# A change to a kernel

A Trainium2 kernel in raw Bass. Each change is traced through the code before it is run; then its result is given, and at the end why.

## The inputs

From the reference program:

~~~python
D_MODEL = 1024
BATCH = 1
SEQ = 256
DEPTH = 1
CHUNK = 64
N_MEM = 256
EPS = 1e-6
ROPE_THETA = 10000.0
RET_HEADS = 4
RET_DK = 64
RET_DV = 128
SWA_HEADS = 4
SWA_KV_HEADS = 2
SWA_DH = 64
SWA_WINDOW = 128
SWA_WIN_CHUNKS = SWA_WINDOW // CHUNK
MEM_HEADS = 4
MEM_DH = 64
N_EXPERTS = 32
TOP_K = 4
D_EXPERT = D_MODEL
SWIGLU_LIMIT = 7.0
SWIGLU_ALPHA = 1.702
MOE_BLOCK = 256
RET_QK_W = RET_HEADS * RET_DK
RET_V_W = RET_HEADS * RET_DV
SWA_Q_W = SWA_HEADS * SWA_DH
SWA_KV_W = SWA_KV_HEADS * SWA_DH
MEM_Q_W = MEM_HEADS * MEM_DH
MEM_KV_W = 2 * MEM_HEADS * MEM_DH
MIX_WIDTH = RET_V_W + SWA_Q_W + MEM_Q_W
IN_SPLITS = (RET_QK_W, RET_QK_W, RET_V_W, RET_V_W, SWA_Q_W, SWA_KV_W, SWA_KV_W, MEM_Q_W)
IN_WIDTH = RET_QK_W * 2 + RET_V_W * 2 + SWA_Q_W + SWA_KV_W * 2 + MEM_Q_W
kernel_name = "hybrid_retention_swa_memory_moe_block"
_drawn_inputs = setup_inputs
def setup_inputs(seed: int = 0) -> dict:
    key = jax.random.key(seed)
    ks = jax.random.split(key, 24)
    f32 = jnp.float32
    nrm = lambda k, shape, s: jax.random.normal(k, shape, f32) * s
    gain = lambda k, shape: 1.0 + 0.02 * jax.random.normal(k, shape, f32)
    x = jax.random.normal(ks[0], (BATCH, SEQ, D_MODEL), f32)
    mem = jax.random.normal(ks[1], (BATCH, N_MEM, D_MODEL), f32)
    offsets = jax.random.randint(ks[2], (BATCH, 1), 0, 64, dtype=jnp.int32) * CHUNK
    positions = (offsets + jnp.arange(SEQ, dtype=jnp.int32)[None, :]).astype(jnp.int32)
    return {
        "x": x,
        "mem": mem,
        "positions": positions,
        "g_mix": gain(ks[3], (DEPTH, D_MODEL)),
        "g_mem": gain(ks[4], (DEPTH, D_MODEL)),
        "w_in": nrm(ks[5], (DEPTH, D_MODEL, IN_WIDTH), D_MODEL ** -0.5),
        "w_mem_kv": nrm(ks[6], (DEPTH, D_MODEL, MEM_KV_W), D_MODEL ** -0.5),
        "swa_q_gain": gain(ks[7], (DEPTH, SWA_DH)),
        "swa_k_gain": gain(ks[8], (DEPTH, SWA_DH)),
        "swa_sinks": nrm(ks[9], (DEPTH, SWA_HEADS), 0.5),
        "mem_q_gain": gain(ks[10], (DEPTH, MEM_DH)),
        "mem_k_gain": gain(ks[11], (DEPTH, MEM_DH)),
        "w_out": nrm(ks[12], (DEPTH, MIX_WIDTH, D_MODEL), MIX_WIDTH ** -0.5),
        "g_ffn": gain(ks[13], (DEPTH, D_MODEL)),
        "w_router": nrm(ks[14], (DEPTH, D_MODEL, N_EXPERTS), D_MODEL ** -0.5),
        "b_router": nrm(ks[15], (DEPTH, N_EXPERTS), 0.01),
        "w_up": nrm(ks[16], (DEPTH, N_EXPERTS, D_MODEL, 2 * D_EXPERT), D_MODEL ** -0.5),
        "b_up": nrm(ks[17], (DEPTH, N_EXPERTS, 2 * D_EXPERT), 0.01),
        "w_down": nrm(ks[18], (DEPTH, N_EXPERTS, D_EXPERT, D_MODEL), D_EXPERT ** -0.5),
        "b_down": nrm(ks[19], (DEPTH, N_EXPERTS, D_MODEL), 0.01),
    }
def setup_inputs(seed=0):
    import zlib
    import numpy as np
    out = dict(_drawn_inputs(seed))
    spreads = {}
    factors = {'g_mem': 7.977,
     'swa_q_gain': 19.191,
     'swa_k_gain': 27.685,
     'swa_sinks': 8.0,
     'mem_q_gain': 6.196,
     'mem_k_gain': 5.577,
     'b_up': 36.727,
     'b_down': 42.49,
     'g_ffn': 4.505,
     'b_router': 7.242}
    for name, (base, spread) in spreads.items():
        noise = np.random.default_rng([zlib.crc32(name.encode()), seed]).standard_normal(out[name].shape)
        drawn = base * np.exp(spread * noise) if base else spread * noise
        out[name] = __import__('jax').numpy.asarray(drawn.astype(out[name].dtype))
    for name, factor in factors.items():
        out[name] = (out[name] * factor).astype(out[name].dtype)
    return out
~~~

## The kernel

This version passes the check below. Parts that the changes do not touch are left out, as marked.

~~~python
from contextlib import ExitStack
import numpy as np
import concourse.bass as bass
from concourse import mybir
P = 128
CHUNK = 64
EPS = 1e-6
ROPE_THETA = 10000.0
RET_HEADS, RET_DV = 4, 128
SWA_HEADS, SWA_KV_HEADS = 4, 2
MEM_HEADS = 4
DH = 64
# ... lines 13 to 19 left out
SLOTS = 64
RING = 12
SLOT_COLS = 4096
# ... lines 23 to 35 left out
CONST_COLS = 0
# ... lines 37 to 39 left out
KEPT_CONSTS, EARLY_CONSTS = CONST_AT["row"][1], CONST_AT["before"][1]
# ... lines 41 to 46 left out
def shape_constants(n_experts):
# ... lines 48 to 68 left out
    pair = np.arange(18) % (n_experts // 2)
    put("row", p[:, None] % n_experts - 2.0 * pair[None, :])
    return c
def layer_kernel(nc, x, mem, x_turned, mem_turned, positions, w_mq, w_in, w_mem_kv, small_params, w_out_rows, w_router, w_moe, b_up,
                 b_down, constants, out):
    _, S, D = x.shape
    E = w_router.shape[2]
    F = b_up.shape[2] // 2
    TILES = S // P
    KD = D // P
    KF = F // P
    PAIRS = E // 2
    BLOCKS = S // SLOTS
    N = 512
# ... lines 83 to 89 stand in the diff
    DOWN_BANKS, TURN_BANKS, BACK_BANK = (0, 2), (0, 1), 2
    RESULT_BANKS = (4, 5, 6, 7)
    assert (S, D, F, E) == (256, 1024, 1024, P // 4) and mem.shape[1] == S
    MIX_CHUNKS = 8
    UP_CHUNKS = KD
    DOWN_CHUNKS = KF // 2
# ... lines 96 to 105 stand in the diff
        def sem(name):
            return ctx.enter_context(nc.semaphore(name))
        psum = ctx.enter_context(nc.psum_tensor("psum", [P, 8, N], F32))
        everything = sb("everything", [P, RING * SLOT_COLS + 7896])
# ... lines 110 to 118 left out
        def taken(slot, *widths):
            at, parts = slot * SLOT_COLS, []
# ... lines 121 to 131 left out
        place = tiles(carve(TILES * (BLOCKS * E + 2)))
# ... lines 133 to 136 left out
        back = tiles(carve(TILES * P))
        expert_start = at[0]
        XT_cols, actT_cols, Y, sig = carve(KD * P), carve(KF * P), carve(D), carve(N)
# ... lines 140 to 156 left out
        ones, before, small, late_const = borrowed(Y, P, P, 224, CONST_COLS - EARLY_CONSTS)
# ... lines 158 to 165 left out
        memP, mqT, mkT, sqT, mk = taken(4, 2048, 512, 512, 512, 512)
        memT_cols, mv, decay = taken(5, KD * S, 512, RET_HEADS * 3 * P)
        rv, retP_cols, rqk, rkT = taken(6, 1024, RET_HEADS * 3 * P, 1024, 512)
# ... lines 169 to 174 left out
        retP, decay = (a.rearrange("p (h n) -> p h n", h=RET_HEADS) for a in (retP_cols, decay))
        rqT = mq.rearrange("p (g n) -> p g n", g=2)
        rkT, sqT, mqT, mkT = (a.rearrange("p (g n) -> p g n", g=2) for a in (rkT, sqT, mqT, mkT))
# ... lines 178 to 183 left out
        mk, mv, rv, rqk, sv, sqk, rg, mq = (tiles(a) for a in (mk, mv, rv, rqk, sv, sqk, rg, mq))
        skT = tmpB[:, 768:1024]
# ... lines 186 to 189 left out
        slots = [ring[:, s, :] for s in range(RING)]
        two_slots = [ring[:, s:s + 2, :].rearrange("p s c -> p (s c)") for s in range(0, RING, 2)]
# ... lines 192 to 218 left out
        ones_ready = sem("ones_ready")
# ... lines 220 to 222 left out
        xT_in, memT_in = [sem(f"xT_in{i}") for i in range(len(FIRST_PIECES) - 1)], sem("memT_in")
        swa_w_in = [sem(f"swa_w_in{i}") for i in range(len(FIRST_PIECES) - 1)]
        bup_in, bdown_in, out_written = sem("bup_in"), sem("bdown_in"), sem("out_written")
        w_mq_in, w_mem_in = sem("w_mq_in"), sem("w_mem_in")
# ... lines 227 to 233 stand in the diff
        dve_step, pool_step = sem("dve_step"), sem("pool_step")
# ... lines 235 to 245 left out
        rg_done, rg_sig, rg_ready = sem("rg_done"), sem("rg_sig"), sem("rg_ready")
        turnedA, turnsA_ready = sem("turnedA"), sem("turnsA_ready")
        turnedB, turnsB_ready = sem("turnedB"), sem("turnsB_ready")
        mem_scored, mem_max_ready, mem_exp, memP_ready = (
            sem("mem_scored"), sem("mem_max_ready"), sem("mem_exp"), sem("memP_ready"))
        swa_scored, swa_max_ready, swa_exp, swaP_ready = (
            sem("swa_scored"), sem("swa_max_ready"), sem("swa_exp"), sem("swaP_ready"))
        ret_scored, retP_ready = sem("ret_scored"), sem("retP_ready")
        memP_turned, memPT_ready = sem("memP_turned"), sem("memPT_ready")
        swaP_turned, swaPT_ready = sem("swaP_turned"), sem("swaPT_ready")
        mem_read, swa_read, ret_read = sem("mem_read"), sem("swa_read"), sem("ret_read")
# ... lines 257 to 259 left out
        mixed, x2_ready = sem("mixed"), sem("x2_ready")
# ... lines 261 to 267 left out
        biased, gathered, xt_ready = sem("biased"), sem("gathered"), sem("xt_ready")
# ... lines 269 to 275 left out
        y_half = sem("y_half")
        down_half, y_ready, combined, y_added = sem("down_half"), sem("y_ready"), sem("combined"), sem("y_added")
# ... lines 278 to 280 left out
        def overflowing(eng):
            eng.wait_ge(count_ready, 1)
            return eng.value_load(count_i[0:1, 0:1], min_val=0, max_val=S) > SLOTS
# ... lines 284 to 290 left out
        def _(sp):
# ... lines 292 to 311 left out
            def two_chunks(idx):
                return w_moe[bass.ds(idx, 1)].rearrange("o r c -> (o r) c")
            def chunk(n):
                return w_moe[n // 2, :, n % 2 * SLOT_COLS:(n % 2 + 1) * SLOT_COLS]
            def first_chunk(j):
                sp.dma_start(slots[j], chunk(j)).then_inc(two_in[j // 2], 16)
            sp.wait_ge(slot_used, 3)
# ... lines 319 to 322 left out
            for j in range(1, 4):
                sp.wait_ge(slot_used, 3 + j)
                first_chunk(j)
            sp.wait_ge(memP_turned, MEM_HEADS)
# ... lines 327 to 329 left out
            sp.wait_ge(ret_read, TILES)
            first_chunk(6)
            sp.wait_ge(swa_read, 1)
            first_chunk(7)
            sp.wait_ge(ret_turned, TILES)
# ... lines 335 to 375 stand in the diff
                    wait_used(q, j)
                    src = chunk(q * PAIR_CHUNKS + j)
                    if j == PAIR_CHUNKS - 2:
                        arrived = two_in[j // 2], tenth_half_in
                    elif j == PAIR_CHUNKS - 1:
                        arrived = quarters_in
                    else:
                        arrived = (odd_in if j % 2 else two_in)[j // 2],
                    size = SLOT_COLS // len(arrived)
                    for k, done in enumerate(arrived):
                        part = slice(k * size, (k + 1) * size)
                        sp.dma_start(slots[j][:, part], src[:, part]).then_inc(done, 16)
            def store_result():
                for n in range(2):
                    for t in range(TILES):
                        sp.wait_ge(y_added, 2 * n + t + 1)
# ... lines 392 to 398 stand in the diff
            with sp.If(overflowing(sp)):
                further_blocks(sp, lambda r, p: pair(r + PAIRS, p))
                store_result()
            with sp.Else():
# ... lines 403 to 405 left out
        def _(pool):
# ... lines 407 to 411 left out
            nc.gpsimd.memset(ones, 1.0).then_inc(ones_ready, 1)
            step(nc.gpsimd.memset(minus_half, -0.5))
            def root(name, summed, done, ss, rs, width):
                n = ss.shape[1]
                pool.wait_ge(summed, done)
# ... lines 417 to 435 left out
        def _(act):
# ... lines 437 to 546 left out
            for t in range(TILES):
                square_half(2 + t)
                act.wait_ge(top_ready, t + 1)
                nc.scalar.activation(powers[:, t], logits[:, t], ACT.Exp, bias=top_neg[:, t:t + 1])
                nc.scalar.activation(top_g[:, t], top_v[:, t, 0:TOP_K], ACT.Exp, bias=top_neg[:, t:t + 1],
                                     accum_out=top_sum[:, t:t + 1]).then_inc(top_exp, 1)
# ... lines 553 to 559 stand in the diff
                    if i == 0:
                        act.wait_ge(gated_turned, q + 1)
                        nc.scalar.activation(back, psum[:, BACK_BANK, 0:256].rearrange("p (t n) -> p t n", t=TILES), ACT.Copy
                                             ).then_inc(back_ready, 1)
                    elif bdown:
                        act.wait_ge(act_ready, 2 * q + 2)
                        act.dma_start(Y[0:E, :], b_down[0]).then_inc(bdown_in, 16)
                    act.wait_ge(act_turned, 2 * q + (i + 1))
                    nc.scalar.activation(actT[:, 4 * i:4 * i + 4],
                                         psum[:, TURN_BANKS[i]].rearrange("p (k s) -> p k s", k=4), ACT.Copy
                                         ).then_inc(actT_ready, 1)
                for n in range(2):
                    if n == 0:
                        act.wait_ge(down_half, q + 1)
                        if bdown:
# ... lines 575 to 589 stand in the diff
        def _(dve):
# ... lines 591 to 599 left out
            for i, k in enumerate(reversed(range(KD))):
                if i in FIRST_PIECES:
                    dve.wait_ge(xT_in[FIRST_PIECES.index(i)], 16)
# ... lines 603 to 682 left out
            def gate(t):
                dve.wait_ge(rg_sig, t + 1)
                V.scalar_tensor_tensor(out=rg[:, t], in0=psum[:, 3 + t], scalar=rs_x[:, t:t + 1], in1=rg[:, t],
                                       op0=ALU.mult, op1=ALU.mult).then_inc(rg_ready, 1)
            for h in range(MEM_HEADS):
                dve.wait_ge(mem_scored, h + 1)
# ... lines 689 to 692 left out
            for h in range(MEM_HEADS):
                dve.wait_ge(mem_exp, 2 * h + 2)
# ... lines 695 to 698 left out
            gate(0)
# ... lines 700 to 706 stand in the diff
                V.tensor_reduce(swa_max[:, 2 * h:2 * h + 1], swaP[:, h, 0:P], AX_X, ALU.max)
# ... lines 708 to 710 left out
            dve.wait_ge(decay_ready, RET_HEADS)
            for h in range(RET_HEADS):
                if h == 2:
                    gate(1)
                dve.wait_ge(ret_scored, h + 1)
                V.scalar_tensor_tensor(out=retP[:, h], in0=psum[:, RET_BANKS[h], 0:3 * P], scalar=SCALE,
                                       in1=decay[:, h], op0=ALU.mult, op1=ALU.mult).then_inc(retP_ready, 1)
# ... lines 718 to 824 left out
            def pair(q, p, first=False):
                if not first:
                    for i in range(2):
                        take_gathered(q, i)
                build_sel(q + 1)
                if not first:
                    dve.wait_ge(back_ready, q)
                build_gated(q, p)
                for i in range(2):
                    dve.wait_ge(up_done, 4 * q + (2 * i + 1))
                    V.tensor_scalar(glu, psum[:, i], LIMIT, None, ALU.min).then_inc(glu_ready, 1)
                    dve.wait_ge(up_done, 4 * q + (2 * i + 2))
                    V.tensor_scalar(lin, psum[:, 2 + i], LIMIT, -LIMIT, ALU.min, ALU.max).then_inc(up_read, 1)
                    dve.wait_ge(up_read, 2 * q + (i + 1))
                    V.scalar_tensor_tensor(out=lin, in0=lin, scalar=1.0, in1=glu, op0=ALU.add, op1=ALU.mult
                                           ).then_inc(lin1_ready, 1)
                    dve.wait_ge(lin1_ready, 2 * q + (i + 1))
                    dve.wait_ge(sig_ready, 2 * q + (i + 1))
                    V.tensor_tensor(sig, lin, sig, ALU.mult).then_inc(act_ready, 1)
                    if i == 0:
                        dve.wait_ge(act_ready, 2 * q + 1)
                        dve.wait_ge(biased, q + 1)
                        build_whose(p + 1)
            def add_result(done):
                for c in range(4):
                    n, t = c // 2, c % 2
                    dve.wait_ge(combined, done - 3 + c)
                    part = xy[:, t, n * N:(n + 1) * N]
                    V.tensor_tensor(part, psum[:, RESULT_BANKS[c]], part, ALU.add).then_inc(y_added, 1)
# ... lines 854 to 859 left out
            with dve.Else():
                add_result(4 * PAIRS)
        @block.tensor
        def _(pe):
# ... lines 864 to 869 stand in the diff
                pe.wait_ge(hT_ready, i + 1)
# ... lines 871 to 902 left out
            def turn_heads(src, b, groups, done):
# ... lines 904 to 907 left out
                mm.then_inc(done, 1)
# ... lines 909 to 916 left out
            turn_heads(lambda t, g: sqk[:, t, 256:384], 1, 1, turnedA)
# ... lines 918 to 929 stand in the diff
            pe.wait_ge(rqk_ready, 2)
# ... lines 931 to 956 stand in the diff
                for b in range(2):
                    for t in range(TILES):
# ... lines 959 to 976 stand in the diff
                for b in range(2):
                    for r in range(2):
                        h = 2 * g + r
                        mm = pe.matmul(psum[r * DH:(r + 1) * DH, 3, g * 256:(g + 1) * 256], mv[:, b, h * DH:(h + 1) * DH],
# ... lines 981 to 988 left out
            for g in range(2):
                pe.wait_ge(swaPT_ready, 2 * g + 2)
                for c, (t, b) in enumerate(((0, 0), (1, 0), (1, 1))):
                    for r in range(2):
                        h = 2 * g + r
                        first = g * 256 + t * P
# ... lines 995 to 997 left out
            def mix(c, steps):
                n, t = c // 2, c % 2
                for i in steps:
                    k = (6, 7, 4, 5, 0, 1, 2, 3)[i]
                    if i == 4 and n == 0:
# ... lines 1003 to 1008 stand in the diff
# ... lines 1009 to 1013 left out
                for k in range(4):
                    first = (4 * i + k) * P
# ... lines 1016 to 1019 left out
                    if k == 0 and c in (1, 3):
                        mm.then_inc(slot_used, 1)
# ... lines 1022 to 1034 left out
            def count(t):
                pe.wait_ge(chosen_ready, t + 1)
                here = psum[:, ROUTE_BANKS[t], 64:64 + E]
                mm = pe.matmul(here, before, chosen[:, t], start=True, stop=t == 0)
# ... lines 1039 to 1045 stand in the diff
            mix(0, range(2))
# ... lines 1047 to 1071 left out
            def bias(p, banks, start=False):
                for n in banks:
                    rows = slice(n * E, (n + 1) * E)
                    mm = pe.matmul(psum[:, n], whose[rows, :], bup_rows[rows, :], start=start, stop=False,
                                   skip_group_check=True)
                return mm
# ... lines 1078 to 1108 left out
            def combine(q, cs=range(4), start=False):
                pe.wait_ge(back_ready, q + 1)
                for c in cs:
                    n, t = c // 2, c % 2
                    pe.wait_ge(y_ready, 2 * q + (n + 1))
                    pe.matmul(psum[:, RESULT_BANKS[c]], back[:, t], Y[:, n * N:(n + 1) * N], start=start, stop=False,
                              skip_group_check=True).then_inc(combined, 1)
            def combine_bdown(cs):
                pe.wait_ge(gatesT_ready, 1)
                pe.wait_ge(bdown_in, 16)
                for c in cs:
                    n, t = c // 2, c % 2
                    mm = pe.matmul(psum[:, RESULT_BANKS[c]], gatesT[0:E, t], Y[0:E, n * N:(n + 1) * N], start=False, stop=False,
                                   skip_group_check=True)
                if c == 3:
                    mm.then_inc(bdown_used, 1)
            def turn_act(q, i):
                pe.wait_ge(act_ready, 2 * q + (i + 1))
# ... lines 1127 to 1152 stand in the diff
                        pe.wait_ge(xt_ready, 1)
# ... lines 1154 to 1179 stand in the diff
                        k = 2 * (j % half) + i
                        for part in range(2):
# ... lines 1182 to 1200 stand in the diff
                pe.wait_ge(back_ready, q + 1)
                for i in range(DOWN_CHUNKS):
                    if i == 1:
                        turn_act(q, 1)
                    if i % 2 == 0:
# ... lines 1206 to 1220 stand in the diff
                                mm = pe.matmul(psum[r:r + SLOTS, DOWN_BANKS[n]], actT[:, 2 * i + k, r:r + SLOTS],
                                               slot[:, column:column + N],
                                               start=i == 0 and k == 0, stop=last and k == 1)
                                if i + k + n + e == 0:
                                    mm.then_inc(slot_used, 1)
# ... lines 1226 to 1258 stand in the diff
    w = w.reshape(e // 2, 2, f // (2 * P), 2, P, 2, n // 2).transpose(0, 2, 4, 5, 3, 1, 6)
    return w.reshape(e // 2, f // (2 * P), P, 4 * n)
# ... lines 1261 to 1293 left out
~~~

## The check

Each version is built for the chip and then run in the instruction-level simulator with its race detector on. The run must end, and the outputs must be finite and agree with the reference within bounds. A version can fail by a data race, a semaphore race, a deadlock, NaN or inf, wrong values, a read of memory that it has not written, or a refusal by the build. The simulator fills memory that was never written with NaN and refuses most reads of bytes that still belong to an earlier tile.

## Change 1, to the kernel above

~~~diff
--- before.py
+++ after.py
@@ -83,7 +83,7 @@
     MQ_BANKS = RV_BANKS = RET_O_BANKS = (2, 7)
     MIXED_BANKS = (0, 1, 3, 4)
     HEAD_BANKS = (5, 6, 0, 1)
-    RET_BANKS = (3, 2, 7, 4)
+    RET_BANKS = (2, 7, 3, 4)
     H2_BANKS, H2_LAST = (2, 7, 5, 6), 3
     ROUTE_BANKS = (2, 5)
     FIRST_GATHER_BANKS, GATHER_BANKS = (6, 7), (1, 3)
@@ -96,10 +96,14 @@
     PAIR_CHUNKS = UP_CHUNKS + DOWN_CHUNKS
     TWOS = PAIR_CHUNKS // 2
     assert RING == PAIR_CHUNKS
-    HALVED, SINGLES = 3, 10
-    TWO_LOADS = [int(sum(3 if j < HALVED else 2 if j < SINGLES else 1.5 for j in (2 * d, 2 * d + 1))) for d in range(TWOS)]
-    FIRST_PIECES = (0, 1, 2, 4, KD)
+    FIRST_ORDER = (0, 1, 4, 5, 2, 3, 6, 7, 8, 9, 10, 11)
+    SECOND_PIECES = {0: (0, 1, 2, 4), 1: (0, 2, 4), 4: (0, 2, 4), 5: (0, 2, 4)}
+    SINGLES, LATE_SLOT = 10, 10
+    TWO_LOADS = [int(sum(1 + (j == LATE_SLOT) + (len(SECOND_PIECES[j]) - 1 if j in SECOND_PIECES else 1 if j < SINGLES else 0.5)
+                         for j in (2 * d, 2 * d + 1))) for d in range(TWOS)]
+    FIRST_PIECES = (0, 1, 2, 4, 6, KD)
     GAIN_COLS = 3 * KD
+    FILLING = 8
     with ExitStack() as ctx:
         def sb(name, shape, dt=F32):
             return ctx.enter_context(nc.sbuf_tensor(name, shape, dt))
@@ -227,7 +231,7 @@
         w_group_in, w_out_in = [sem(f"w_group_in{n}") for n in range(3)], [sem(f"w_out_in{n}") for n in range(2)]
         two_in = [sem(f"two_in{d}") for d in range(TWOS)]
         odd_in = [sem(f"odd_in{j}") for j in (1, 3, 5, 7, 9)]
-        eleventh_in, tenth_half_in = sem("eleventh_in"), sem("tenth_half_in")
+        tenth_half_in = sem("tenth_half_in")
         quarters_in = [sem(f"quarter_in{i}") for i in range(4)]
         half_used = sem("half_used")
         slot_used = sem("slot_used")
@@ -335,41 +339,57 @@
             first_chunk(8)
             sp.wait_ge(slot_used, MIX_CHUNKS - 1)
             first_chunk(9)
-            sp.wait_ge(slot_used, MIX_CHUNKS)
-            first_chunk(10)
+            for i, part in enumerate((slice(SLOT_COLS // 2, SLOT_COLS), slice(0, SLOT_COLS // 2))):
+                if i == 0:
+                    sp.wait_ge(half_used, 1)
+                else:
+                    sp.wait_ge(mixed, 2 * TILES)
+                sp.dma_start(slots[LATE_SLOT][:, part], chunk(LATE_SLOT)[:, part]).then_inc(two_in[LATE_SLOT // 2], 16)
             sp.wait_ge(routed, TILES)
             first_chunk(11)
             def wait_used(q, j):
                 sp.wait_ge(slot_used, q * PAIR_CHUNKS + (MIX_CHUNKS - PAIR_CHUNKS + j + 1))
+            def credit(d):
+                for arrived in (odd_in[d],) if d < TWOS - 1 else (tenth_half_in, *quarters_in):
+                    sp.sem_inc(arrived, 16)
             def second_pair():
-                for j in range(HALVED):
-                    for i in range(2):
-                        if i == 0:
-                            sp.wait_ge(half_used, j + 1)
+                halves = 1
+                for place, j in enumerate(FIRST_ORDER[:SINGLES]):
+                    pieces = SECOND_PIECES.get(j, (0, 4))
+                    for c0, c1 in zip(pieces, pieces[1:]):
+                        if c1 < 4:
+                            halves += 1
+                            sp.wait_ge(half_used, halves)
                         else:
-                            wait_used(1, j)
-                        part = slice(i * SLOT_COLS // 2, (i + 1) * SLOT_COLS // 2)
+                            wait_used(1, place)
+                        part = slice(c0 * SLOT_COLS // 4, c1 * SLOT_COLS // 4)
                         sp.dma_start(slots[j][:, part], chunk(PAIR_CHUNKS + j)[:, part]).then_inc(two_in[j // 2], 16)
-                for j in range(HALVED, SINGLES):
-                    wait_used(1, j)
-                    sp.dma_start(slots[j], chunk(PAIR_CHUNKS + j)).then_inc(two_in[j // 2], 16)
                 for d in range(SINGLES // 2, TWOS):
                     wait_used(1, 2 * d + 1)
                     sp.dma_start(two_slots[d], two_chunks(TWOS + d)).then_inc(two_in[d], 16)
-                sp.sem_inc(eleventh_in, 16)
-            def pair(q, p):
                 for d in range(TWOS):
-                    wait_used(q, 2 * d + 1)
-                    sp.dma_start(two_slots[d], two_chunks(p * TWOS + d)).then_inc(two_in[d], 16)
-                sp.sem_inc(eleventh_in, 16)
+                    credit(d)
+            def pair(q, p, single=0):
+                for d in range(TWOS):
+                    if d < single:
+                        for i, done in enumerate((two_in[d], odd_in[d])):
+                            wait_used(q, 2 * d + i)
+                            sp.dma_start(slots[2 * d + i], chunk(q * PAIR_CHUNKS + 2 * d + i)).then_inc(done, 16)
+                    else:
+                        wait_used(q, 2 * d + 1)
+                        sp.dma_start(two_slots[d], two_chunks(p * TWOS + d)).then_inc(two_in[d], 16)
+                        credit(d)
             def pair_before_last():
                 q = PAIRS - 2
                 for d in range(TWOS - 1):
                     wait_used(q, 2 * d + 1)
                     sp.dma_start(two_slots[d], two_chunks(q * TWOS + d)).then_inc(two_in[d], 16)
-                for j, done in ((PAIR_CHUNKS - 2, two_in[TWOS - 1]), (PAIR_CHUNKS - 1, eleventh_in)):
+                    credit(d)
+                for j, done in ((PAIR_CHUNKS - 2, two_in[TWOS - 1]), (PAIR_CHUNKS - 1, quarters_in[0])):
                     wait_used(q, j)
                     sp.dma_start(slots[j], chunk(q * PAIR_CHUNKS + j)).then_inc(done, 16)
+                for arrived in (tenth_half_in, *quarters_in[1:]):
+                    sp.sem_inc(arrived, 16)
             def last_pair():
                 q = PAIRS - 1
                 for j in range(PAIR_CHUNKS):
@@ -392,7 +412,9 @@
                         sp.dma_start(out[0, t * P:(t + 1) * P, n * N:(n + 1) * N], xy[:, t, n * N:(n + 1) * N]
                                      ).then_inc(out_written, 16)
             second_pair()
-            with sp.Fori(2, PAIRS - 2) as q:
+            pair(2, 2, single=3)
+            pair(3, 3, single=1)
+            with sp.Fori(4, PAIRS - 2) as q:
                 pair(q, q)
             pair_before_last()
             last_pair()
@@ -553,7 +575,7 @@
             act.wait_ge(gates_turned, 1)
             nc.scalar.activation(gatesT[0:E], psum[0:E, 4, 0:256].rearrange("p (t n) -> p t n", t=TILES), ACT.Copy
                                  ).then_inc(gatesT_ready, 1)
-            def pair(q, bdown=False, last=False):
+            def pair(q, bdown=False):
                 for i in range(2):
                     act.wait_ge(glu_ready, 2 * q + (i + 1))
                     nc.scalar.activation(sig, glu, ACT.Sigmoid, scale=ALPHA).then_inc(sig_ready, 1)
@@ -575,15 +597,14 @@
                             act.wait_ge(bdown_used, 1)
                     else:
                         act.wait_ge(slot_used, pair_used(q))
-                    parts = ((0, N // 2, y_half), (N // 2, N, y_ready)) if last and n == 1 else ((0, N, y_ready),)
+                    parts = ((0, N // 2, y_half), (N // 2, N, y_ready)) if n == 1 else ((0, N, y_ready),)
                     for lo, hi, ready in parts:
                         nc.scalar.activation(Y[:, n * N + lo:n * N + hi], psum[:, DOWN_BANKS[n], lo:hi], ACT.Copy
                                              ).then_inc(ready, 1)
             pair(0)
             pair(1, bdown=True)
-            with act.Fori(2, PAIRS - 1) as q:
+            with act.Fori(2, PAIRS) as q:
                 pair(q)
-            pair(PAIRS - 1, last=True)
             with act.If(overflowing(act)):
                 further_blocks(act, lambda r, p: pair(r + PAIRS))
         @block.vector
@@ -700,7 +721,7 @@
             def by_chunk(a):
                 return a.rearrange("p (c m) -> p c m", m=CHUNK)
             for h in range(SWA_HEADS):
-                dve.wait_ge(swa_scored, h + 1)
+                dve.wait_ge(swa_scored, (1, 3, 2, 4)[h])
                 step(V.scalar_tensor_tensor(out=by_chunk(swaP[:, h]), in0=by_chunk(psum[:, HEAD_BANKS[h], 0:3 * P]),
                                             scalar=SCALE, in1=constant("band").unsqueeze(2).to_broadcast([P, 6, CHUNK]),
                                             op0=ALU.mult, op1=ALU.add))
@@ -864,6 +885,9 @@
             def turn(dst, src):
                 n = src.shape[0]
                 return pe.transpose(dst, src, ident[0:n, 0:n])
+            pe.wait_ge(ones_ready, 1)
+            for _ in range(FILLING):
+                pe.matmul(psum[:, 4, 0:P], ones, ones, start=True, stop=True)
             for i, k in enumerate(reversed(range(KD))):
                 if i in FIRST_PIECES:
                     pe.wait_ge(swa_w_in[FIRST_PIECES.index(i)], 16)
@@ -918,12 +942,14 @@
             pe.wait_ge(mq_ready, 2)
             project(1, 1, RV_BANKS[1], rv_done, range(4))
             pe.wait_ge(turnsA_ready, 4)
-            for h in range(MEM_HEADS):
-                r = DH * (h % 2)
+            for g in range(MEM_HEADS // 2):
                 for t in range(TILES):
-                    mm = pe.matmul(psum[:, HEAD_BANKS[h], t * 256:(t + 1) * 256], mqT[r:r + DH, h // 2, t * P:(t + 1) * P],
-                                   mkT[r:r + DH, h // 2, :], start=True, stop=True)
-                mm.then_inc(mem_scored, 1)
+                    for h in (2 * g, 2 * g + 1):
+                        r = DH * (h % 2)
+                        mm = pe.matmul(psum[:, HEAD_BANKS[h], t * 256:(t + 1) * 256], mqT[r:r + DH, g, t * P:(t + 1) * P],
+                                       mkT[r:r + DH, g, :], start=True, stop=True)
+                        if t == TILES - 1:
+                            mm.then_inc(mem_scored, 1)
             project(1, 1, RV_BANKS[1], rv_done, range(4, KD))
             pe.wait_ge(rqk_ready, 1)
             project(2, 0, 3, rg_done, used=1)
@@ -931,26 +957,32 @@
             pe.wait_ge(rv_ready, 2)
             turn_heads(lambda t, g: rqk[:, t, g * P:(g + 1) * P], 2, 2, turnedB)
             turn_heads(lambda t, g: rqk[:, t, (2 + g) * P:(3 + g) * P], 7, 2, turnedB)
-            for h in range(SWA_HEADS):
-                pe.wait_ge(mem_exp, 2 * h + 2)
-                r = DH * (h // 2)
+            pe.wait_ge(mem_exp, 2 * MEM_HEADS)
+            for g in range(2):
                 for t in range(TILES):
-                    mm = pe.matmul(psum[:, HEAD_BANKS[h], t * P:(2 * t + 1) * P], sqT[r:r + DH, h % 2, t * P:(t + 1) * P],
-                                   skT[r:r + DH, 0:(t + 1) * P], start=True, stop=True)
-                mm.then_inc(swa_scored, 1)
+                    for h in (g, g + 2):
+                        r = DH * (h // 2)
+                        mm = pe.matmul(psum[:, HEAD_BANKS[h], t * P:(2 * t + 1) * P],
+                                       sqT[r:r + DH, g, t * P:(t + 1) * P], skT[r:r + DH, 0:(t + 1) * P],
+                                       start=True, stop=True)
+                        if t == TILES - 1:
+                            mm.then_inc(swa_scored, 1)
             project(2, 1, 4, rg_done)
-            def score_ret(h):
-                r = DH * (h % 2)
-                mm = pe.matmul(psum[:, RET_BANKS[h], 0:256], rkT[r:r + DH, h // 2, 0:P], rqT[r:r + DH, h // 2, :],
-                               start=True, stop=True)
-                if h == 0:
-                    mm.then_inc(slot_used, 1)
-                pe.matmul(psum[:, RET_BANKS[h], 256:384], rkT[r:r + DH, h // 2, P:2 * P], rqT[r:r + DH, h // 2, P:2 * P],
-                          start=True, stop=True).then_inc(ret_scored, 1)
+            def score_ret(g):
+                for b in range(2):
+                    for h in (2 * g, 2 * g + 1):
+                        r = DH * (h % 2)
+                        if h == 3 and b == 0:
+                            pe.wait_ge(rg_ready, 2)
+                        mm = pe.matmul(psum[:, RET_BANKS[h], b * 256:256 + b * P], rkT[r:r + DH, g, b * P:(b + 1) * P],
+                                       rqT[r:r + DH, g, b * P:2 * P], start=True, stop=True)
+                        if b == 1:
+                            mm.then_inc(ret_scored, 1)
+                        elif h == 0:
+                            mm.then_inc(slot_used, 1)
             pe.wait_ge(turnsB_ready, 2)
             pe.wait_ge(rg_ready, 1)
-            for h in range(3):
-                score_ret(h)
+            score_ret(0)
             for h in range(MEM_HEADS):
                 pe.wait_ge(memP_ready, 2 * h + 2)
                 pe.wait_ge(swa_max_ready, h + 1)
@@ -959,18 +991,19 @@
                         c = b * 256 + t * P
                         mm = turn(psum[:, HEAD_BANKS[h], c:c + P], memP[:, h, t, b * P:(b + 1) * P])
                 mm.then_inc(memP_turned, 1)
-            pe.wait_ge(rg_ready, 2)
-            score_ret(3)
-            pe.wait_ge(retP_ready, 4)
-            for h in range(RET_HEADS):
-                mm = pe.matmul(psum[:, RET_O_BANKS[0], h * P:(h + 1) * P], retP[:, h, 0:P], rv[:, 0, h * P:(h + 1) * P],
-                               start=True, stop=True)
-            mm.then_inc(ret_read, 1)
-            for h in range(RET_HEADS):
-                pe.matmul(psum[:, RET_O_BANKS[1], h * P:(h + 1) * P], retP[:, h, P:2 * P], rv[:, 0, h * P:(h + 1) * P],
-                          start=True, stop=False)
-                mm = pe.matmul(psum[:, RET_O_BANKS[1], h * P:(h + 1) * P], retP[:, h, 2 * P:3 * P],
-                               rv[:, 1, h * P:(h + 1) * P], start=False, stop=True)
+            score_ret(1)
+            for g in range(2):
+                pe.wait_ge(retP_ready, 2 * g + 2)
+                for h in (2 * g, 2 * g + 1):
+                    mm = pe.matmul(psum[:, RET_O_BANKS[0], h * P:(h + 1) * P], retP[:, h, 0:P], rv[:, 0, h * P:(h + 1) * P],
+                                   start=True, stop=True)
+                if g == 1:
+                    mm.then_inc(ret_read, 1)
+                for h in (2 * g, 2 * g + 1):
+                    pe.matmul(psum[:, RET_O_BANKS[1], h * P:(h + 1) * P], retP[:, h, P:2 * P], rv[:, 0, h * P:(h + 1) * P],
+                              start=True, stop=False)
+                    mm = pe.matmul(psum[:, RET_O_BANKS[1], h * P:(h + 1) * P], retP[:, h, 2 * P:3 * P],
+                                   rv[:, 1, h * P:(h + 1) * P], start=False, stop=True)
             mm.then_inc(ret_read, 1)
             for g in range(2):
                 pe.wait_ge(memPT_ready, 2 * g + 2)
@@ -1003,6 +1036,8 @@
                         pe.wait_ge(cat_ret, t + 1)
                     mm = pe.matmul(psum[:, MIXED_BANKS[c]], catT[:, k, t * P:(t + 1) * P],
                                    w_out_sb[n][:, k], start=i == 0, stop=i == KD - 1)
+                    if c == 3 and i == KD // 2 - 1:
+                        mm.then_inc(half_used, 1)
                 if i == KD - 1:
                     mm.then_inc(mixed, 1)
             def turn_h2(c):
@@ -1039,7 +1074,6 @@
                 if t == 1:
                     mm = pe.matmul(here, ones, chosen[:, 0], start=False, stop=True)
                 mm.then_inc(placed, 1)
-            pe.wait_ge(ones_ready, 1)
             pe.wait_ge(swaPT_ready, 4)
             pe.wait_ge(w_out_in[0], 16)
             pe.wait_ge(cat_mem, 1)
@@ -1127,26 +1161,23 @@
                 for k in range(4):
                     mm = turn(psum[:, TURN_BANKS[i], k * P:(k + 1) * P], sig[:, k * P:(k + 1) * P])
                 mm.then_inc(act_turned, 1)
-            def wait_chunk(q, j, first, last, own):
+            def wait_chunk(q, j, first):
                 if first:
                     if j % 2 == 0:
-                        pe.wait_ge(two_in[j // 2], 32)
+                        pe.wait_ge(two_in[j // 2], 48 if j == LATE_SLOT else 32)
                 elif j % 2 == 0:
                     pe.wait_ge(two_in[j // 2], q * 16 + 16 * (TWO_LOADS[j // 2] - 1))
-                elif last and j < PAIR_CHUNKS - 1:
-                    pe.wait_ge(odd_in[j // 2], 16)
-                elif not last and not own and j == PAIR_CHUNKS - 1:
-                    pe.wait_ge(eleventh_in, q * 16)
-            def pair(q, p, first=False, second=False, own=False, last_pair=False):
+                elif j < PAIR_CHUNKS - 1:
+                    pe.wait_ge(odd_in[j // 2], q * 16)
+            def pair(q, p, first=False, second=False, own=False):
                 half = UP_CHUNKS // 2
-                for j in range(UP_CHUNKS):
+                order = FIRST_ORDER[:UP_CHUNKS] if first else range(UP_CHUNKS)
+                for place, j in enumerate(order):
                     if first and j == 0:
                         pe.wait_ge(xt_first, 1)
                     elif not first and j == 0:
                         pe.wait_ge(up_read, 2 * q)
                         gather(q, range(KD // 2))
-                        if not own:
-                            combine(q - 1, (0,), start=second)
                         pe.wait_ge(y_ready, 2 * q)
                         pe.wait_ge(xt_ready, 2 * q + 1)
                     elif first and j == 1:
@@ -1154,26 +1185,24 @@
                     elif j == 1:
                         gather(q, range(KD // 2, KD))
                         if not own:
-                            combine(q - 1, (1,), start=second)
+                            combine(q - 1, (2,), start=second)
                     elif j == 2:
                         if not first and not own:
-                            combine(q - 1, (2, 3), start=second)
+                            combine(q - 1, (3,), start=second)
                         pe.wait_ge(xt_ready, 2 * q + 2)
-                    if j == half - 1 and first:
-                        bias(0, (1, 3), start=True).then_inc(biased, 1)
-                    elif j == half - 1:
+                    if j == half - 1 and not first:
                         pe.wait_ge(whose_ready, q + 1)
                         bias(p, (0, 2))
-                    elif j == half + 1 and not first:
+                    elif j == (UP_CHUNKS - 1 if first else half + 1):
                         bias(p, (1, 3)).then_inc(biased, 1)
-                    elif j == half + 2:
+                    if j == (UP_CHUNKS - 1 if first else half + 2):
                         pe.wait_ge(gated_ready, q + 1)
                         pe.wait_ge(up_read, 2 * q + 1)
                         turn(psum[:, BACK_BANK, 0:P], gated[:, 0])
                         turn(psum[:, BACK_BANK, P:2 * P], gated[:, 1]).then_inc(gated_turned, 1)
-                    elif j == UP_CHUNKS - 1:
+                    if j == UP_CHUNKS - 1:
                         turn_act(q, 0)
-                    wait_chunk(q, j, first, last_pair, own)
+                    wait_chunk(q, j, first)
                     weights = [slots[j][:, k * 2 * F:(k + 1) * 2 * F] for k in range(2)]
                     last = j % half == half - 1
                     for i in range(2):
@@ -1182,19 +1211,23 @@
                             bank = j // half + 2 * part
                             for e in range(2):
                                 r = e * SLOTS
-                                column = e * 2 * N + part * N
+                                column = (2 * part + e) * N
                                 mm = pe.matmul(psum[r:r + SLOTS, bank], XT[:, k, r:r + SLOTS],
-                                               weights[i][:, column:column + N], start=k == 0 and not first,
+                                               weights[i][:, column:column + N],
+                                               start=k == 0 and not (first and j < half),
                                                stop=k == KD - 1, skip_group_check=True)
-                                if j == half and i + part + e == 0:
+                                if place > 0 and order[place - 1] == half - 1 and i + part + e == 0:
                                     mm.then_inc(slot_used, 1)
+                            if first and j == 0 and i + part == 0:
+                                mm.then_inc(half_used, 1)
                             if last and i == 1:
                                 mm.then_inc(up_done, 1)
-                        if first and i == 0 and j < HALVED:
+                        if first and i == 0 and j in SECOND_PIECES:
                             mm.then_inc(half_used, 1)
-                        if first and i == 0 and j == 1:
+                        if first and i == 0 and j == half + 1:
                             gather_first(0, range(KD // 2, KD))
                             gather_first(1, range(KD // 2, KD))
+                        elif first and i == 0 and j == 2:
                             turn_gates()
                     if not last:
                         mm.then_inc(slot_used, 1)
@@ -1206,15 +1239,15 @@
                         pe.wait_ge(actT_ready, 2 * q + (i // 2 + 1))
                     last = i == DOWN_CHUNKS - 1
                     slot = slots[UP_CHUNKS + i]
-                    wait_chunk(q, UP_CHUNKS + i, first, last_pair, own)
+                    wait_chunk(q, UP_CHUNKS + i, first)
                     for n in range(2):
-                        if last_pair and i == DOWN_CHUNKS - 2 and n == 1:
-                            pe.wait_ge(tenth_half_in, 16)
+                        if not first and i == DOWN_CHUNKS - 2 and n == 1:
+                            pe.wait_ge(tenth_half_in, q * 16)
                         for k in range(2):
-                            if last_pair and last:
-                                pe.wait_ge(quarters_in[2 * n + k], 16)
-                                if (n, k) == (1, 1):
-                                    combine(q, (0, 1))
+                            if last and (n, k) == (1, 1):
+                                combine(q, (0, 1), start=first)
+                            if last and not first:
+                                pe.wait_ge(quarters_in[2 * n + k], q * 16)
                             for e in range(2):
                                 r = e * SLOTS
                                 column = ((2 * n + k) * 2 + e) * N
@@ -1226,33 +1259,30 @@
                             if last and k == 1 and n == 0:
                                 mm.then_inc(down_half, 1)
                     mm.then_inc(slot_used, 1)
-                    if second and i >= 2:
-                        combine_bdown((0, 1) if i == 2 else (2, 3))
+                    if second and i == DOWN_CHUNKS - 2:
+                        combine_bdown(range(4))
                 if own:
-                    combine(q)
-                elif last_pair:
-                    pe.wait_ge(y_half, 1)
-                    pe.matmul(psum[:, RESULT_BANKS[2], 0:N // 2], back[:, 0], Y[:, N:N + N // 2], start=False, stop=False,
-                              skip_group_check=True)
-                    pe.wait_ge(y_ready, 2 * q + 2)
-                    pe.matmul(psum[:, RESULT_BANKS[2], N // 2:N], back[:, 0], Y[:, N + N // 2:2 * N], start=False, stop=False,
-                              skip_group_check=True).then_inc(combined, 1)
-                    combine(q, (3,))
+                    combine(q, (2, 3))
             pair(0, 0, first=True)
             pair(1, 1, second=True)
-            with pe.Fori(2, PAIRS - 1) as q:
+            overflow = overflowing(pe)
+            with pe.Fori(2, PAIRS) as q:
                 pair(q, q)
-            with pe.If(overflowing(pe)):
-                pair(PAIRS - 1, PAIRS - 1, last_pair=True)
+            pe.wait_ge(y_half, PAIRS)
+            pe.matmul(psum[:, RESULT_BANKS[2], 0:N // 2], back[:, 0], Y[:, N:N + N // 2], start=False, stop=False,
+                      skip_group_check=True)
+            pe.wait_ge(y_ready, 2 * PAIRS)
+            pe.matmul(psum[:, RESULT_BANKS[2], N // 2:N], back[:, 0], Y[:, N + N // 2:2 * N], start=False, stop=False,
+                      skip_group_check=True).then_inc(combined, 1)
+            combine(PAIRS - 1, (3,))
+            with pe.If(overflow):
                 further_blocks(pe, lambda r, p: pair(r + PAIRS, p, own=True))
-            with pe.Else():
-                pair(PAIRS - 1, PAIRS - 1, last_pair=True)
 def by_rows(w):
     k, n = w.shape[0] // P, w.shape[1]
     return w.reshape(k, P, n).transpose(1, 0, 2).reshape(P, k * n)
 def up_chunks(w):
     e, d, n = w.shape
-    w = w.reshape(e // 2, 2, d // (2 * P), 2, P, 2, 2, n // 4).transpose(0, 6, 2, 4, 3, 1, 5, 7)
+    w = w.reshape(e // 2, 2, d // (2 * P), 2, P, 2, 2, n // 4).transpose(0, 6, 2, 4, 3, 5, 1, 7)
     return w.reshape(e // 2, d // P, P, 2 * n)
 def down_chunks(w):
     e, f, n = w.shape
~~~

### Trace

1. The hunks in order.
 - `RET_BANKS` becomes (2, 7, 3, 4).
 - New constants: `FIRST_ORDER`, `SECOND_PIECES`, `LATE_SLOT`, new `TWO_LOADS`, one more entry in `FIRST_PIECES`, and `FILLING`.
 - `eleventh_in` goes.
 - SP: slot 10 is loaded in two halves. `credit`, `second_pair`, `pair(single=)` and `pair_before_last` count `two_in`, `odd_in`, `tenth_half_in` and `quarters_in` anew.
 - ACT: `y_half` rises in every pair, and the Fori runs to `PAIRS`.
 - DVE: the `swa_scored` targets become (1, 3, 2, 4).
 - PE: filling matmuls go to bank 4. Score loops alternate heads, retention output goes by groups, and `half_used` also rises in `mix`.
 - PE experts: pair 0 runs in a new chunk order, with bias, gates and `combine` moved. The last pair joins the loop.
 - `up_chunks` swaps the expert and part axes.

2. Filling: `pe.wait_ge(ones_ready, 1)` precedes eight matmuls reading `ones`, and `nc.gpsimd.memset(ones, 1.0).then_inc(ones_ready, 1)` writes all of it. Bank 4's later matmuls are on the same queue, whose matmuls complete in program order. No printed line has another engine touching bank 4 this early. `FIRST_PIECES` indices run 0 to 4 against five semaphores; the DMAs that raise them are left out.

3. Memory scores: h=0 and h=1 alternate in banks 5 and 6, then h=2 and h=3 in 0 and 1. The increments at t=1 come in head order, so DVE's `mem_scored` h+1 still fits. Row tiles 0 and 64 write different banks, as the Trainium skill's PSUM page requires.

4. Sliding-window scores finish in the order 0, 2, 1, 3. DVE's targets 1, 3, 2, 4 for h=0..3 name exactly those counts. Can `pe.wait_ge(mem_exp, 8)` before the first score deadlock? DVE waits for every `mem_exp` before its first `swa_scored`, and the second `rg_done` already followed `mem_exp` 8 in the old order. No cycle shows.

5. Retention: `score_ret(0)` writes banks 2 and 7 after `turnsB_ready` 2. `score_ret(1)` writes bank 3 after `rg_ready` 1 and bank 4 after `rg_ready` 2. DVE reaches `gate(1)` after heads 0 and 1, whose scores are already issued, so this closes. Columns are 0:256 against `rqT` 0:256, then 256:384 against 128:256. The output for g=0 overwrites banks 2 and 7 after `retP_ready` 2, and those two increments are precisely DVE's reads of banks 2 and 7. Heads 2 and 3 sit in 3 and 4. In bank 7 each head's group closes before the next `start=True`, so cleared bits lose no open sum. `ret_read` 1 falls after all four heads of bank 2.

6. Slot 10: the upper half waits for `half_used` 1, raised after c=3, i=3, when k=6, 7, 4, 5 have been read. The lower half waits for `mixed` 4. Is c=2 through with the upper half by then? The calls of `mix` are left out; with tiles taken in order of c it is. This access is the one least supported by printed lines.

7. `TWO_LOADS`:
 - d=0: 4+3=7.
 - d=1: 4.
 - d=2: 3+3=6.
 - d=3 and d=4: 4 each.
 - d=5: int(2.5+1.5)=4.

 Actual increments through pair 1 are 2+5=7, 2+2, 2+4=6, 4, 4 and 3+1=4. The PE target 16·`TWO_LOADS` at q=1 agrees, and each later pair adds one. The first-pair targets are 32, and 48 for chunk 10 (two halves plus chunk 11). No second load on these semaphores is issued before PE has used a chunk behind that wait.

8. Early refills: `half_used` goes 1 in `mix`, 2 at j=0 part 0, 3 at j=0 part 1, then 4, 5, 6 after i=0 of j=1, 4, 5. SP begins with `halves = 1` and asks for 2, 3 (slot 0), 4 (slot 1), 5 (slot 4), 6 (slot 5). Quarter 0 is columns 0:1024, which `(2 * part + e) * N` reads with i=0, part=0. The transpose (0,6,2,4,3,5,1,7) puts part before expert, so data and columns match.

9. `slot_used` by place: 9 after j=0, 10 after 1, 11 after 4, 12 after 5, 13 after 2. Chunk 3 is signalled by the first matmul of j=6 (14), and j=6 gives 15. Chunk 7 is signalled by the first down matmul (16), and the down chunks give 17 to 20. `wait_used(1, place)` asks for 9+place. The order matches, and no matmul carries two increments.

10. Credits: PE in pair 1 needs `odd_in` 16, given only after `wait_used(1, 11)`, value 20. Pair 0 reaches 20 without any odd wait, so no deadlock. Pair 2 raises `odd_in[0..2]` by DMA to 32, and pair 3 raises only `odd_in[0]` by DMA. A middle pair gets credits. Through q=14 each count is 14·16. At q=14, `quarters_in[0]` carries the whole chunk 11 and is waited first, so credits on the other three expose nothing. At q=15 every wait is 240, matched by one DMA each. Each new increment follows a `wait_used` that PE reaches past its older wait, so a wait cannot be met by a later load.

11. Pair 0 arithmetic: j=4 has k=0 and now `start=True` on banks 1 and 3. Its bias is added before j=7 with `start=False`. Banks 0 and 2 keep `start` false for j<4; their opening bias is left out but needed by the old code too. XT k=0..3 suffices for chunks 0, 1, 4, 5. The second gather is issued in j=5, before j=2 waits for `xt_ready` 2. Chunk 3 precedes 7, so `up_done` 1, 2 still mean banks 0, 2. The `biased`, `gated_turned`, then `turn_act` order at j=7 waits only on DVE work preceding DVE's own wait for `biased`.

12. Does moving `turn_gates` to j=2 block anything? ACT takes the gates after printed earlier work and before `pair(0)`. No printed XT copy lies behind the gates; XT's first copies are left out.

13. Combine: `(0, 1)` of pair q is issued in its last down chunk. It needs `y_ready` 2q+1, which ACT gives after `down_half` q+1, already issued. In pair 1 ACT also needs `bdown_used`, and `combine_bdown(range(4))` runs one chunk earlier. Banks 4 and 5 start in pair 0, 6 and 7 at pair 1's j=1 and j=2, so every bank starts before b_down is added. Does bank 4's start collide with ACT's read of the gates? `back_ready` 1 comes from a later instruction of ACT's strict FIFO. Y's second half is read at j=1 and j=2 of the next pair, before ACT may rewrite it. `back` is rewritten only after `gated_turned` at j=6.

14. Ending: after pair 15 PE waits `y_half` 16 and `y_ready` 32; ACT raises them once and twice per pair. `combined` reaches 61, 62, 63, 64 for c=0..3, which are `add_result`'s targets. `overflow` is loaded before the loop, after `count_ready`, whose producer is left out; a producer after DVE's pairs would block, but no printed line suggests one. Further pairs continue the counts at q=16.

15. All printed counts, banks and layouts close. The riskiest new access is the early load of slot 10's upper half, closed by `if c == 3 and i == KD // 2 - 1` only given in-order tiles. The early bank 2 and 7 overwrite closes on `pe.wait_ge(retP_ready, 2 * g + 2)`. The forecast is a pass, with the remaining doubt in left-out lines.

Verdict before the run: it passes the check (chance of passing: 83 in 100).

### Result

The version passed the check. It also gave the right result on a Trainium2 chip.

## Why change 1 passed

A near version failed with a semaphore race:

~~~text
SemaphoreRace: PE (I-1885) waits for semaphore $133 two_in5 >= 32, which can be met by SP (I-99) (incremented it to 16), SP (I-101) (incremented it to 32) and also by SP (I-101) (incremented it to 32), SP (I-103) (incremented it to 48): on hardware the wait may pass after either.
~~~

From that version to this one (the hunks that bear on the fault; 14 others are left out):

~~~diff
--- before.py
+++ after.py
@@ -1149,15 +1162,13 @@
                     mm = turn(psum[:, TURN_BANKS[i], k * P:(k + 1) * P], sig[:, k * P:(k + 1) * P])
                 mm.then_inc(act_turned, 1)
-            def wait_chunk(q, j, first, last, own):
+            def wait_chunk(q, j, first):
                 if first:
                     if j % 2 == 0:
-                        pe.wait_ge(two_in[j // 2], 32)
+                        pe.wait_ge(two_in[j // 2], 48 if j == LATE_SLOT else 32)
                 elif j % 2 == 0:
                     pe.wait_ge(two_in[j // 2], q * 16 + 16 * (TWO_LOADS[j // 2] - 1))
-                elif last and j < PAIR_CHUNKS - 1:
-                    pe.wait_ge(odd_in[j // 2], 16)
-                elif not last and not own and j == PAIR_CHUNKS - 1:
-                    pe.wait_ge(eleventh_in, q * 16)
-            def pair(q, p, first=False, second=False, own=False, last_pair=False):
+                elif j < PAIR_CHUNKS - 1:
+                    pe.wait_ge(odd_in[j // 2], q * 16)
+            def pair(q, p, first=False, second=False, own=False):
                 half = UP_CHUNKS // 2
                 order = FIRST_ORDER[:UP_CHUNKS] if first else range(UP_CHUNKS)
~~~

`two_in[5]` is raised by three separate DMAs for the first pair: the two halves of `LATE_SLOT` 10, then `first_chunk(11)`. All three can be in flight together.

The near version waited for 32. Its message says that `two_in5 >= 32` can be met by I-99 with I-101, or by I-101 with I-103. By issue order these are likely the upper half, the lower half and chunk 11. The wait could therefore pass with a half of slot 10 missing. It could also pass without chunk 11, which has no wait of its own in pair 0.

The new line is `pe.wait_ge(two_in[j // 2], 48 if j == LATE_SLOT else 32)`. 48 is the sum of all three, so no subset meets it. The next increment of `two_in[5]` follows `wait_used(1, 11)`, `slot_used` 20. PE reaches that value only after its last down chunk, behind this wait. From pair 1 on, the `(j == LATE_SLOT)` term makes `TWO_LOADS[5]` 4, matching three first loads and one second.

The rule comes from the message, and the Trainium skill's DMA page agrees: two DMAs in flight on one semaphore can fill each other's count. The kernel before the change loaded slot 10 whole, so 32 covered both first loads on `two_in[5]`, chunks 10 and 11.

The trace in hindsight. The forecast was right. Step 7 decided it: "48 for chunk 10 (two halves plus chunk 11)", with `TWO_LOADS[5]` recounted as 4, and steps 9 and 10 put `wait_used(1, 11)`, the wait before the next load, at `slot_used` 20. Step 15 ranked slot 10's early overwrite as riskiest, whereas the near failure lay in the wait for its arrival.

Steps 2, 6, 11, 12 and 14 leaned on left-out lines: first loads, the calls of `mix`, the opening bias, the first XT copies and the producer of `count_ready`. The pass settles these doubts for the paths that the check ran; whether it entered the overflow branch is not shown.

To carry over. When one load is split into several DMAs on a shared semaphore, raise the consumer's first wait to the sum of every increment that can be in flight, the neighbouring chunk's included, and check that the next increment is ordered behind that wait or behind the increments that it counts.
